# A change to a kernel

A Trainium2 kernel in Tile. Each change is traced through the code before it is run; then its result is given, and at the end why.

## The inputs

From the reference program:

~~~python
D_MODEL = 1024
BATCH = 1
SEQ = 1024
DEPTH = 1
HEAD_DIM = 64
ATTN_Q_HEADS = D_MODEL // (2 * HEAD_DIM)
ATTN_KV_HEADS = ATTN_Q_HEADS // 4
ATTN_GROUP = ATTN_Q_HEADS // ATTN_KV_HEADS
ATTN_WIDTH = ATTN_Q_HEADS * HEAD_DIM
KV_WIDTH = ATTN_KV_HEADS * HEAD_DIM
WINDOW = 128
BLOCK = 128
ROPE_THETA = 500000.0
ROT_DIM = HEAD_DIM // 4
RWKV_HEADS = D_MODEL // (2 * HEAD_DIM)
RWKV_WIDTH = RWKV_HEADS * HEAD_DIM
DECAY_RANK = 64
ICLR_RANK = 64
GATE_RANK = 128
N_BRANCH = 2
D_FF = 4 * D_MODEL
PLE_DIM = 256
NORM_EPS = 1e-6
GN_EPS = 64e-5
O_Q = 0
O_K = O_Q + ATTN_WIDTH
O_V = O_K + KV_WIDTH
O_RWKV = O_V + KV_WIDTH
RWKV_COLS = 3 * RWKV_WIDTH + DECAY_RANK + ICLR_RANK + GATE_RANK
O_GATE = O_RWKV + RWKV_COLS
IN_COLS = O_GATE + N_BRANCH * D_MODEL
kernel_name = 'hybrid_swa_rwkv7_encoder'
_drawn_inputs = setup_inputs
def setup_inputs(seed: int = 0) -> dict:
    key = jax.random.key(seed)
    ks = jax.random.split(key, 32)
    f32 = jnp.float32
    L = DEPTH
    def nrm(k, shape, scale):
        return jax.random.normal(k, shape, f32) * scale
    def gain(k, shape):
        return 1.0 + 0.05 * jax.random.normal(k, shape, f32)
    return {
        'x': nrm(ks[0], (BATCH, SEQ, D_MODEL), 1.0),
        'p': nrm(ks[1], (DEPTH, BATCH, SEQ, PLE_DIM), 1.0),
        'norm_mix': gain(ks[2], (L, D_MODEL)),
        'w_in': nrm(ks[3], (L, D_MODEL, IN_COLS), D_MODEL ** -0.5),
        'shift_mu': jax.random.uniform(ks[4], (L, RWKV_COLS), f32),
        'q_norm': gain(ks[5], (L, HEAD_DIM)),
        'k_norm': gain(ks[6], (L, HEAD_DIM)),
        'sink': nrm(ks[7], (L, ATTN_Q_HEADS), 0.5),
        'w0': jax.random.uniform(ks[8], (L, 2, RWKV_WIDTH), f32, minval=-6.0, maxval=1.0),
        'w2': nrm(ks[9], (L, 2, DECAY_RANK, RWKV_WIDTH), 0.1),
        'a0': nrm(ks[10], (L, 2, RWKV_WIDTH), 0.5),
        'a2': nrm(ks[11], (L, 2, ICLR_RANK, RWKV_WIDTH), ICLR_RANK ** -0.5),
        'g2': nrm(ks[12], (L, GATE_RANK, RWKV_WIDTH), GATE_RANK ** -0.5),
        'k_k': 0.85 + 0.05 * jax.random.normal(ks[13], (L, RWKV_WIDTH), f32),
        'k_a': gain(ks[14], (L, RWKV_WIDTH)),
        'r_k': nrm(ks[15], (L, 2, RWKV_HEADS, HEAD_DIM), 0.1),
        'lnx_w': gain(ks[16], (L, RWKV_WIDTH)),
        'lnx_b': nrm(ks[17], (L, RWKV_WIDTH), 0.02),
        'w_up_attn': nrm(ks[18], (L, ATTN_WIDTH, D_MODEL), ATTN_WIDTH ** -0.5),
        'w_up_rwkv': nrm(ks[19], (L, RWKV_WIDTH, D_MODEL), RWKV_WIDTH ** -0.5),
        'w_out': nrm(ks[20], (L, D_MODEL, D_MODEL), D_MODEL ** -0.5),
        'norm_ffn': gain(ks[21], (L, D_MODEL)),
        'w_ff1': nrm(ks[22], (L, D_MODEL, D_FF), D_MODEL ** -0.5),
        'w_ff2': nrm(ks[23], (L, D_FF, D_MODEL), D_FF ** -0.5),
        'norm_ple': gain(ks[24], (L, D_MODEL)),
        'w_ple_gate': nrm(ks[25], (L, D_MODEL, D_MODEL), D_MODEL ** -0.5),
        'w_ple': nrm(ks[26], (L, PLE_DIM, D_MODEL), PLE_DIM ** -0.5),
    }
def setup_inputs(seed=0):
    import zlib
    import numpy as np
    out = dict(_drawn_inputs(seed))
    spreads = {}
    factors = {'q_norm': 8.0,
     'k_norm': 8.0,
     'sink': 8.0,
     'w2': 4.656,
     'k_k': 3.871,
     'k_a': 3.558,
     'lnx_w': 3.877,
     'lnx_b': 8.0,
     'norm_ple': 26.988}
    for name, (base, spread) in spreads.items():
        noise = np.random.default_rng([zlib.crc32(name.encode()), seed]).standard_normal(out[name].shape)
        drawn = base * np.exp(spread * noise) if base else spread * noise
        out[name] = __import__('jax').numpy.asarray(drawn.astype(out[name].dtype))
    for name, factor in factors.items():
        out[name] = (out[name] * factor).astype(out[name].dtype)
    return out
~~~

## The kernel

This version passes the check below. Parts that the changes do not touch are left out, as marked.

~~~python
from contextlib import ExitStack
import numpy as np
import concourse.bass as bass
import concourse.tile as tile
from concourse import mybir
from concourse._compat import with_exitstack
F32 = mybir.dt.float32
F32R = mybir.dt.float32r
AF = mybir.ActivationFunctionType
ALU = mybir.AluOpType
AX = mybir.AxisListType
PSUM = bass.MemoryType.PSUM
DRAM = bass.MemoryType.DRAM
P = 128
T = 1024
DM = 1024
NT = T // P
KT = DM // P
C = 64
NCH = T // C
NP = 4
NH = 8
ND = 2
# ... lines 24 to 42 left out
NAT = (0, 1)
WQP = (0, 2, 4)
WQPIN = 8
N1AT = 5
# ... lines 47 to 54 stand in the diff
_n = 0
for _name, _w in (("mu", 14), ("w0", 8), ("a0", 8), ("k_k", 4), ("k_a", 4), ("r_k", 8), ("lnx_w", 4), ("lnx_b", 4)):
    PC[_name] = _n
    _n += _w
NPC = _n
def shape_constants():
    i = np.arange(P)
    one = np.zeros((P, P), np.float32)
    one[(i[:, None] // 64) == (i[None, :] // 64)] = 1.0
    gm = np.zeros((P, ND, P), np.float32)
# ... lines 65 to 72 left out
    inv = np.power(np.float32(500000.0), -np.arange(8, dtype=np.float32) * np.float32(2.0) / np.float32(16))
# ... lines 74 to 109 left out
def block_kernel(ctx: ExitStack, tc: tile.TileContext, I: dict, out: bass.AP):
    nc = tc.nc
    def pool(stack, name, bufs=1, **kw):
        return stack.enter_context(tc.tile_pool(name=name, bufs=bufs, reuse_waits="tile", **kw))
    G = pool(ctx, "glob")
    DR = pool(ctx, "dram", space=DRAM)
    def const(name, shape):
        t_ = G.tile(shape, F32, name=name)
        nc.sync.dma_start(t_, I[name])
        return t_
    ra_d = DR.tile([ND, NCH, P, NP, P], F32, name="ra_d")
    bk_d = DR.tile([ND, NCH, P, NP, P], F32, name="bk_d")
    v_d = DR.tile([T, NH * 64], F32, name="v_d")
    sg_d = DR.tile([P, T], F32, name="sg_d")
    bv_d = DR.tile([NP, P, T], F32, name="bv_d")
    at_d = DR.tile([P, NP, T], F32, name="at_d")
    g_d = DR.tile([2 * KT, P, T], F32, name="g_d")
    mg_d = DR.tile([KT, P, T], F32, name="mg_d")
    x1_d = DR.tile([T, DM], F32, name="x1_d")
    hid_d = {r: DR.tile([FF // P // 2, P, 512], F32, name="hid_" + r) for r in ("A11", "A12", "A22", "S1", "S2", "S3", "S4")}
# ... lines 130 to 135 stand in the diff
        ms = pl.tile([P, width], F32, name="ms", tag="rs_ms")
        nc.vector.tensor_scalar(out=ms, in0=ss, scalar1=1.0 / n, scalar2=eps, op0=ALU.mult, op1=ALU.add)
        r = pl.tile([P, width], F32, name="rstd", tag="rs_r")
        nc.gpsimd.tensor_tensor(out=r, in0=ms, in1=neghalf.broadcast_to([P, width]), op=ALU.pow)
        return r
    def after(ins, prev):
        tc.add_manual_dep(
            ins.ins, prev.ins.name,
            mybir.DependencyInfo(mybir.DependencyClass.NoSync, mybir.DependencyReason.DATA),
            reason="keep_in_program_order")
    def split(hi, lo, src, lo_eng=None, pin=False):
        a = nc.scalar.copy(hi, src)
        b = (lo_eng or nc.vector).tensor_tensor(out=lo, in0=src, in1=hi.bitcast(F32), op=ALU.subtract)
        if pin:
            tc.keep_in_program_order(a)
            tc.keep_in_program_order(b)
    def load_w(pl, tag, src, n, bufs=2, sbufs=2, lo_eng=None, stag=None, parts=1, stages=()):
        k = src.shape[1]
        hi = pl.tile([P, k, n], F32R, name="whi", tag=tag + "_hi", bufs=bufs)
        lo = pl.tile([P, k, n], F32R, name="wlo", tag=tag + "_lo", bufs=bufs)
        step = k // parts
        for i in range(0, k, step):
            spl, stg, sb = stages[(i // step) % len(stages)] if stages else (pl, stag or tag + "_st", sbufs)
            st = spl.tile([P, step, n], F32, name="wst", tag=stg, bufs=sb)
# ... lines 160 to 173 stand in the diff
        n = len(pairs)
        for i, (ah, al, bh, bl) in enumerate(pairs):
            nc.tensor.matmul(ps, ah, bh, start=(i == 0), stop=False)
            nc.tensor.matmul(ps, ah, bl, start=False, stop=False)
            nc.tensor.matmul(ps, al, bh, start=False, stop=(i == n - 1))
    def norm_tile(pl, xt, gain, t, parts=1, pin=False, tag="nt_xs", **kw):
        xs = pl.tile([P, DM], F32, name="xs", tag=tag, **kw)
        ss = pl.tile([P, 1], F32, name="ss", tag="nt_ss")
# ... lines 182 to 191 left out
    def transpose_steps(pp, tag, xs, hi_of, lo_of, nk=KT, bufs=2, pin=False):
        for q in range(0, nk, 4):
            w = min(4, nk - q)
            tp = pp.tile([P, 4, P], F32, name="tp", tag=tag, bufs=bufs)
# ... lines 196 to 200 left out
        for _ in transpose_steps(*a, **kw):
# ... lines 202 to 206 left out
    Hh, Hl = [None, None], [None, None]
    for i, ph in ((1, PH1), (0, PH0)):
        Hh[i] = ph.tile([P, KT, 512], F32R, name=f"hh{i}")
        Hl[i] = ph.tile([P, KT, 512], F32R, name=f"hl{i}")
    w_in = I["w_in"].rearrange("(k p) n -> p k n", p=P)
    def proj_steps(c0):
        hi, lo = load_w(PW, "w", w_in[:, :, c0:c0 + P], P, parts=2)
        for h in range(2):
            ps = PMM.tile([P, 512], F32, name="mm", tag="mm", bufs=2)
            mm3(ps, [(hi[:, k, :], lo[:, k, :], Hh[h][:, k, :], Hl[h][:, k, :]) for k in range(KT)])
# ... lines 217 to 228 stand in the diff
            yield
    QW = pool(sQ, "wqkv")
    PMM = pool(sMM, "psA", space=PSUM, side="right")
    with ExitStack() as s0:
# ... lines 233 to 239 left out
        def load_wq(k, eng):
            st = QW.tile([P, 768], F32, name="wqs", bufs=3) if k not in (3, 4) else QW.tile([P, 768], F32, name="wqs", tag="qkv", bufs=2)
            eng.dma_start(st, w_in[:, k, 0:768])
            hi = QW.tile([P, 768], F32R, name=f"wqh{k}")
            lo = QW.tile([P, 768], F32R, name=f"wql{k}")
# ... lines 245 to 247 left out
        ident = const("ident", [P, P])
# ... lines 249 to 278 left out
        parts = []
        def heads(t):
            q2, k4 = parts[t]
            for q in range(3):
                tp = PT0.tile([P, 4, P], F32, name="qtp", tag="tp0", bufs=2)
                for j in range(4):
                    src = q2[:, 4 * q + j, :, :] if q < 2 else k4[:, j // 2, j % 2, :, :]
# ... lines 286 to 318 left out
        for t in range(NT):
# ... lines 320 to 322 left out
            if t == NT - 1:
                sA.close()
                PW = pool(sW, "wA", side="right")
# ... lines 326 to 330 left out
            pss = [PT0.tile([P, 384], F32, name="psq", bufs=4) for _ in range(2)]
# ... lines 332 to 362 left out
            ps = PMM.tile([P, 512], F32, name="mm", tag="mm", bufs=2)
# ... lines 364 to 372 left out
        for _ in h6:
# ... lines 374 to 382 left out
        for _ in h7:
# ... lines 384 to 387 left out
    gmask = const("gmask", [P, ND, P])
# ... lines 389 to 391 left out
    one64_r = G.tile([P, P], F32R, name="one64_r")
    Dt = G.tile([P, ND, NP, NCH], F32, name="Dt")
    def col(name, j):
        return pc[:, PC[name] + j:PC[name] + j + 1]
    with ExitStack() as s1:
        A1 = pool(s1, "prep")
        PX = pool(s1, "psx", space=PSUM)
        one = A1.tile([P, P], F32, name="one", tag="kk", bufs=1)
# ... lines 400 to 427 left out
        def shifted(c0, mi, pss=None, pin=False):
# ... lines 429 to 438 left out
            sm = A1.tile([P, T], F32, name="sm", bufs=1)
# ... lines 440 to 465 left out
        def sums2(w, src):
# ... lines 467 to 476 left out
            pss = []
# ... lines 478 to 483 left out
        def add_bonus(p, rk, vz):
# ... lines 485 to 488 left out
            for q in range(2):
                tp = PX.tile([P, 4, P], F32, name="vtp", tag="px", bufs=6)
# ... lines 491 to 504 left out
        def proj_with(c0, hooks):
            hi, lo = load_w(PW, "w", w_in[:, :, c0:c0 + P], P, parts=2)
            pss, i = [], 0
            for h in range(2):
                ps = PMM.tile([P, 512], F32, name="mm", tag="mm", bufs=2)
# ... lines 510 to 516 left out
        for p in range(NP):
# ... lines 518 to 537 left out
            for d in range(ND):
# ... lines 539 to 543 left out
                Lc = th.rearrange("p (c t) -> p c t", t=C)
# ... lines 545 to 558 left out
                def ch(x):
# ... lines 560 to 574 left out
                else:
                    nc.vector.scalar_tensor_tensor(out=rk, in0=kd, scalar=col("r_k", NP + p), in1=rk, op0=ALU.mult, op1=ALU.add)
                    nc.vector.tensor_tensor(out=rk, in0=rk, in1=rz, op=ALU.mult)
                nc.sync.dma_start(ra_d[d, :, :, p, :].rearrange("c q x -> q c x"), ra.rearrange("q c a t -> q c (a t)"))
                nc.sync.dma_start(bk_d[d, :, :, p, :].rearrange("c q x -> q c x"), bk.rearrange("q c a t -> q c (a t)"))
            bonus = add_bonus(p, rk, vz)
# ... lines 581 to 589 stand in the diff
        nc.sync.dma_start(V, va_d.rearrange("(t q) c -> q t c", q=P))
        A3 = A2
        sink = A3.tile([P, NH], F32, name="sink")
        getattr(nc, BQ).dma_start(sink, I["qkn"][:, 640:648].partition_broadcast(P))
        nsink = A3.tile([P, NH], F32, name="nsink")
        nc.vector.tensor_scalar_mul(nsink, sink, -1.0)
        for n in range(NT):
            qT = A3.tile([P, NH, P], F32R, name="qT", bufs=2)
            nc.gpsimd.dma_start(qT, qT_d[n])
            k0, k1 = max(n - 1, 0), min(n + 2, NT)
            nk = k1 - k0
            b0 = k0 - (n - 1)
            pTs = []
            for kv in range(2):
# ... lines 604 to 606 left out
                sums = A3.tile([P, 4], F32, name="sums", bufs=2)
                es = A3.tile([P, 4], F32, name="es", bufs=2)
                sm = A3.tile([P, 4, 3 * P], F32, name="smk", bufs=2)
                for h in range(4):
# ... lines 611 to 613 left out
                    nc.vector.tensor_tensor_reduce(
                        out=sm[:, h, 0:nk * P], in0=sc, in1=band[:, b0:b0 + nk, :].rearrange("p b t -> p (b t)"), scale=1.0,
                        scalar=-3.0e38, op0=ALU.add, op1=ALU.max, accum_out=mx[:, h:h + 1])
                nc.vector.scalar_tensor_tensor(out=nm, in0=mx, scalar=-0.125, in1=nsink[:, hs], op0=ALU.mult, op1=ALU.min)
                nc.vector.tensor_tensor(out=es, in0=sink[:, hs], in1=nm, op=ALU.add)
                nc.scalar.activation(out=es, in_=es, func=AF.Exp)
                for h in range(4):
                    nc.scalar.activation(out=sm[:, h, 0:nk * P], in_=sm[:, h, 0:nk * P], func=AF.Exp, scale=0.125, bias=nm[:, h:h + 1],
                                         accum_out=sums[:, h:h + 1])
                nc.vector.tensor_tensor(out=es, in0=es, in1=sums, op=ALU.add)
                nc.vector.reciprocal(es, es)
# ... lines 625 to 631 stand in the diff
                    if h % 2 == 0:
                        nc.vector.tensor_copy(pT[:, 0:nk, h, :], pt[:, 0:nk, :])
                    else:
                        nc.scalar.copy(pT[:, 0:nk, h, :], pt[:, 0:nk, :])
            po = PA.tile([P, 4, P], F32, name="po", tag="po", bufs=1)
            for j in range(nk):
                for kv in range(2):
                    nc.tensor.matmul(po[kv * 64:kv * 64 + 64], V[:, k0 + j, kv * 64:kv * 64 + 64], pTs[kv][:, j, :, :], start=(j == 0), stop=(j == nk - 1))
# ... lines 640 to 648 stand in the diff
    PB = pool(sPB, "psB", space=PSUM)
    sR, sE, sU = ExitStack(), ExitStack(), ExitStack()
# ... lines 651 to 657 stand in the diff
        UA = epi["UA"] = pool(sU, "ua", side="right")
        for h in range(2):
            hs = slice(512 * h, 512 * h + 512)
            aTh = UA.tile([P, NP, 512], F32R, name="aTh", tag="aTh", bufs=1)
            aTl = UA.tile([P, NP, 512], F32R, name="aTl", tag="aTl", bufs=1)
            for k in range(NP):
                at = UA.tile([P, 512], F32, name="atl", tag="mgt", bufs=2)
                nc.sync.dma_start(at, at_d[:, k, hs])
                split(aTh[:, k, :], aTl[:, k, :], at)
            for m in range(KT):
                st = UA.tile([P, NP, P], F32, name="wust", tag="wu_st", bufs=2)
                for a in range(2):
                    nc.sync.dma_start(st[a * 64:a * 64 + 64], wua[a][:, :, m * P:(m + 1) * P])
                hi = UA.tile([P, NP, P], F32R, name="wuhi", tag="wu_hi", bufs=3)
                lo = UA.tile([P, NP, P], F32R, name="wulo", tag="wu_lo", bufs=3)
                split(hi, lo, st, nc.gpsimd)
# ... lines 674 to 680 stand in the diff
    filler = beside()
    def fill(n=1 << 30):
        for _ in range(n):
            if next(filler, 0) == 0:
                break
    def tset(ap, e):
        v = ap.rearrange("q (a t) -> q a t", a=4)
        return v[:, 1:3, :] if e == 0 else v[:, 0::3, :]
# ... lines 689 to 694 stand in the diff
        rw[e] = (rwh, rwl)
        if e == 0:
            epi["g2"] = E_.tile([P, 512], F32, name="g2")
            nc.sync.dma_start(epi["g2"], I["g2"])
            epi["eps"] = E_.tile([P, 1], F32, name="gne")
            nc.vector.memset(epi["eps"], GN_EPS)
        def parts2(p, src):
            hi, lo = (r.rearrange("q p (a t) -> q p a t", a=2)[:, p] for r in (rwh, rwl))
            split(hi, lo, src)
# ... lines 704 to 711 stand in the diff
        lv = E_.tile([P, NP, 2, 256], F32, name="lv", bufs=1)
        yvs = [tset(y[:, p, :], e) for p in range(NP)]
        yparts, sparts = {}, {}
        for p in range(NP + 2):
            if p > 1:
                last_ln = nc.scalar.activation(out=lv[:, p - 2], in_=mean2(sparts.pop(p - 2)), func=AF.Ln, bias=epi["eps"])
            if 0 < p <= NP:
                yv = yvs[p - 1]
                nc.vector.tensor_tensor(out=yv, in0=yv, in1=mean2(yparts.pop(p - 1)), op=ALU.subtract)
# ... lines 721 to 725 left out
            yield
        for p in range(NP):
# ... lines 728 to 731 left out
            a = nc.scalar.activation(out=rs, in_=lv[:, p], func=AF.Exp, scale=-0.5)
            if EXPIN[e]:
                after(a, last_ln)
# ... lines 735 to 956 stand in the diff
    sX, sO, sPF = ExitStack(), ExitStack(), ExitStack()
    wov = I["w_out"].rearrange("(k p) n -> p k n", p=P)
    wo = {}
    wur = I["w_up_rwkv"].rearrange("(k p) n -> p k n", p=P)
    mTh, mTl = [None, None], [None, None]
    UA = epi["UA"]
    def up_rwkv(e):
        mTh[e] = AC[e].tile([P, KT, 512], F32R, name=f"mh{e}", tag="ab0", bufs=1)
        mTl[e] = AC[e].tile([P, KT, 512], F32R, name=f"ml{e}", tag="ab1", bufs=1)
        for m in range(KT):
            hi, lo = load_w(UA, "wu", wur[:, :, m * P:(m + 1) * P], P, bufs=3, sbufs=2)
            g = UA.tile([P, 2, 256], F32, name="g1t", tag="g1t", bufs=2)
            nc.sync.dma_start(g, tset(g_d[KT + m], e))
# ... lines 970 to 976 stand in the diff
            nc.vector.scalar_tensor_tensor(out=g, in0=g, scalar=1.0, in1=ps, op0=ALU.add, op1=ALU.mult)
            nc.vector.tensor_tensor(out=g, in0=g, in1=mg, op=ALU.add)
            split(mTh[e][:, m, :], mTl[e][:, m, :], g.rearrange("q a t -> q (a t)"))
            yield
    ep, up = epilogue(1), up_rwkv(0)
    for i in range(EPUP[0]):
        next(ep)
    for i, _ in enumerate(up):
        for _ in range(EPUP[1 + i]):
            next(ep, None)
    for _ in ep:
        pass
# ... lines 989 to 994 stand in the diff
    WOS = pool(sWS, "wos")
    def load_wo1(n):
        wo[n] = load_w(WO1, f"wo{n}", wov[:, :, 256 * n:256 * n + 256], 256, bufs=1, parts=2, stages=[(WOS, "wo_st", 3)])
    up = up_rwkv(1)
    for m in range(KT + 1):
# ... lines 1000 to 1002 left out
        next(up, None)
# ... lines 1004 to 1018 left out
    PT = pool(sPF, "psT", space=PSUM, side="right")
# ... lines 1020 to 1032 left out
    def w1_op(p, r):
        st = wraw[p]
        A = {(i, j): st[:, i, 4 * j:4 * j + 4, :] for i in range(2) for j in range(2)}
# ... lines 1036 to 1044 left out
            nc.vector.tensor_tensor(out=s4, in0=A[0, 1], in1=wsum[p, "S2"], op=ALU.subtract)
        src_ = wsum[p, r] if r[0] == "S" else A[int(r[1]) - 1, int(r[2]) - 1]
        hi = W1.tile([P, 4, P], F32R, name="w1h", tag="h" + r, bufs=1)
        lo = W1.tile([P, 4, P], F32R, name="w1l", tag="l" + r, bufs=1)
        split(hi, lo, src_)
        wop[p, r] = hi, lo
    with ExitStack() as s7:
# ... lines 1052 to 1054 left out
        def out_proj(i, ns):
# ... lines 1056 to 1058 left out
            for n in ns:
                nsl = slice(256 * n, 256 * n + 256)
                hi, lo = wo[n]
                ps = PF.tile([P, 256], F32, name="mmo", tag="ff2", bufs=3)
# ... lines 1063 to 1084 left out
        def nf_quads(i):
            for q in range(2):
                tp = PT.tile([P, 4, P], F32, name="tp", tag="tpf", bufs=2)
# ... lines 1088 to 1118 left out
        (_, b12), (_, b22) = nf_quads(4 + j)
# ... lines 1120 to 1134 left out
    SUMS = {"A11": "B11", "S2": "T2", "S1": "T1", "A12": "B21", "S3": "T3", "S4": "B22", "A22": "T4"}
    def bank():
        return PG.tile([P, 512], F32, name="ff1ps", tag="w", bufs=6)
    def product(ps, p, r, start=True):
        ah, al = wop[p, r]
        bh, bl = right[SUMS[r]]
# ... lines 1141 to 1143 left out
    def tmp(name, bufs=1):
# ... lines 1145 to 1247 left out
        hi, lo = (pl.tile([P, 512], F32R, name=x_, bufs=bufs) for x_ in names)
# ... lines 1249 to 1266 left out
    def acc(shape=(P, 512), name="ff2ps"):
        return PH.tile(list(shape), F32, name=name, tag="acc", bufs=8)
    def sum_of(op, a_, b_, out_=None):
        o_ = F2.tile([P, 512], F32, name="tmp", bufs=2) if out_ is None else out_
# ... lines 1271 to 1325 left out
        tl_ = [[F2.tile([P, 4, P], F32R, name="hp", tag=g, bufs=NR2) for g in gs] for gs in (("sh", "sl"), ("th", "tl"))]
# ... lines 1327 to 1329 left out
    for ip, (lr_, rr_, bs, fresh) in enumerate(PRODS):
# ... lines 1331 to 1375 left out
        if ip == 3:
            sB11.close()
            PLEW = pool(sP, "plew")
# ... lines 1379 to 1396 left out
        (pph, ppl), hp = nxt
        nxt = [None, None]
        xv, rows = tok(k)
# ... lines 1400 to 1438 left out
    arrays, I = {}, {}
# ... lines 1440 to 1442 left out
        I[name] = nc.dram_tensor(f"in_{name}_dram", a.shape, mybir.dt.from_np(a.dtype), kind="ExternalInput").ap()
# ... lines 1444 to 1448 left out
~~~

## The check

Each version is built for the chip and then run in the instruction-level simulator with its race detector on. The run must end, and the outputs must be finite and agree with the reference within bounds. A version can fail by a data race, a semaphore race, a deadlock, NaN or inf, wrong values, a read of memory that it has not written, or a refusal by the build. The simulator fills memory that was never written with NaN and refuses most reads of bytes that still belong to an earlier tile. Tile gives a tile its slot at its first write; tiles of one tag take their slots in the order in which the code first writes them, while other ready work may be reordered; a deadlock over slots is found when the kernel is built. The race detector takes semaphore waits and drains, with what follows from them, as order. Queue order serves between TensorE's matmuls and transposes, except in the row-tile case below; on another engine it does not order a compute instruction's write after an earlier compute instruction's read, whatever the distance. It also counts as data races, when nothing orders them, two engines on one PSUM bank and 32-partition quadrant, reads included; two matmuls from different row tiles of one tiling mode into one bank and quadrant; and two Pool instructions in which different Q7 cores both read or both write the same 16 partitions, the cores being counted from each operand's start partition. A wait on an engine's compute instruction covers its earlier compute instructions. Most reads of SBUF or PSUM bytes last written under another tensor's name are refused, padding included.

## Change 1, to the kernel above

~~~diff
--- before.py
+++ after.py
@@ -47,8 +47,10 @@
 SQPIN = (1, 2, 3, 4, 5, 6, 7)
 TPB = 2
 F0 = (28, 28, 28, 28, 40)
-FILL = (96, 2, 0, 2, 7, 12, 6)
-WARM = (1, 1, 3)
+FILL0 = 24
+FILL = (9, 9, 15)
+FILLQ = 8
+QOFF_AT = 4
 GN_EPS = 64e-5
 W_SCALE = -0.5 * float(np.exp(np.float64(-0.5)))
 PC = {}
@@ -130,6 +132,7 @@
     kT_d = DR.tile([P, 2, 2, T], F32R, name="kT_d")
     qT_d = DR.tile([NT, P, NH, P], F32R, name="qT_d")
     va_d = DR.tile([T, P], F32, name="va_d")
+    zi_d = DR.tile([P, 32, 64], F32, name="zi_d")
     neghalf = G.tile([P, 1], F32, name="neghalf")
     nc.vector.memset(neghalf, -0.5)
     def rstd_of(pl, ss, n, width, eps):
@@ -160,14 +163,16 @@
             nc.sync.dma_start(st, src[:, i:i + step])
             split(hi[:, i:i + step], lo[:, i:i + step], st, lo_eng or nc.gpsimd)
         return hi, lo
-    def mm3_steps(ps, pairs):
+    def mmo(*a, **kw):
+        tc.keep_in_program_order(nc.tensor.matmul(*a, **kw))
+    def mm3_steps(ps, pairs, mm=nc.tensor.matmul):
         n = len(pairs)
         for i, (ah, al, bh, bl) in enumerate(pairs):
-            nc.tensor.matmul(ps, ah, bh, start=(i == 0), stop=False)
+            mm(ps, ah, bh, start=(i == 0), stop=False)
             yield
-            nc.tensor.matmul(ps, ah, bl, start=False, stop=False)
+            mm(ps, ah, bl, start=False, stop=False)
             yield
-            nc.tensor.matmul(ps, al, bh, start=False, stop=(i == n - 1))
+            mm(ps, al, bh, start=False, stop=(i == n - 1))
             if i < n - 1:
                 yield
     def mm3(ps, pairs):
@@ -217,12 +222,12 @@
             yield ps
     def proj(c0):
         return list(proj_steps(c0))
-    def gates(h):
+    def gates(h, mm=nc.tensor.matmul):
         for m in range(2 * KT):
             c0 = O_GATE + m * P
             hi, lo = load_w(PW, "w", w_in[:, :, c0:c0 + P], P, parts=2)
             ps = PMM.tile([P, 512], F32, name="gmm", tag="mm", bufs=2)
-            yield from mm3_steps(ps, [(hi[:, k, :], lo[:, k, :], Hh[h][:, k, :], Hl[h][:, k, :]) for k in range(KT)])
+            yield from mm3_steps(ps, [(hi[:, k, :], lo[:, k, :], Hh[h][:, k, :], Hl[h][:, k, :]) for k in range(KT)], mm)
             th = PW.tile([P, 512], F32, name="gth", tag="gth", bufs=2)
             nc.scalar.activation(out=th, in_=ps, func=AF.Tanh, scale=0.5)
             nc.sync.dma_start(g_d[m, :, 512 * h:512 * h + 512], th)
@@ -581,9 +586,90 @@
         fill0(NP - 1, 4)
         for _ in bonus:
             pass
+    NB = 4
+    own = [slice(0, 64), slice(64, 128)]
+    oth = [slice(64, 128), slice(0, 64)]
+    def chunk(s, d):
+        return s if d == 0 else NCH - 1 - s
+    def zi_tile(pl, name):
+        z = pl.tile([P, 32, 64], F32, name=name, bufs=1)
+        nc.gpsimd.memset(z[32:64, :, 0:32], 0.0)
+        nc.gpsimd.memset(z[64:96, :, 32:64], 0.0)
+        return z
+    def low_products(pl, ps_of, b, mm):
+        lt = pl.tile([P, 32, 64], F32, name="lt", bufs=1)
+        for ci in range(NB):
+            s = NB * b + ci
+            la, lb = ([pl.tile([P, NP, 64], F32, name=n, bufs=3) for _ in range(ND)] for n in ("la", "lb"))
+            for d in range(ND):
+                nc.sync.dma_start(la[d], ra_d[d, chunk(s, d)][:, :, 0:64])
+                nc.sync.dma_start(lb[d], bk_d[d, chunk(s, d)][:, :, 64 * d:64 * d + 64])
+            pss = [ps_of([P, NP, 64], "lps") for _ in range(2)]
+            for j in range(NP):
+                for q in range(2):
+                    for d in range(ND):
+                        e = q ^ d
+                        rows = slice(64 * e, 64 * e + 64)
+                        l_, r_ = (lb, la) if d == 0 else (la, lb)
+                        mm(pss[e][own[d], j, :], l_[d][rows, j, :], r_[d][rows, j, :], start=True, stop=True)
+            for e in range(2):
+                nc.scalar.copy(lt[:, 8 * ci + e:8 * ci + 8:2, :], pss[e])
+        return lt
+    def inverse(pl, lt):
+        Lc = pl.tile([P, 32, 32], F32, name="Lc", tag="inv", bufs=3)
+        for r0 in range(0, P, 32):
+            k = r0 // 32 % 2
+            nc.scalar.copy(Lc[r0:r0 + 32].rearrange("s t p -> s p t"), lt[r0:r0 + 32, :, 32 * k:32 * k + 32])
+        Lp = pl.tile([P, 32, 32], F32, name="Lp", tag="inv", bufs=3)
+        nc.vector.transpose(out=Lp, in_=Lc)
+        Z = pl.tile([P, 32, 32], F32, name="Z", tag="inv", bufs=3)
+        nc.gpsimd.memset(Z, 0.0)
+        nc.gpsimd.memset(Z.rearrange("p r c -> p (r c)")[:, ::33], 1.0)
+        tmp = pl.tile([P, 256], F32, name="tmp", bufs=1)
+        for t in range(31):
+            n, m = 31 - t, t + 1
+            tv = tmp[:, 0:n * m].rearrange("p (n m) -> p n m", m=m)
+            nc.vector.tensor_tensor(
+                out=tv, in0=Lp[:, t + 1:32, t:t + 1].broadcast_to([P, n, m]),
+                in1=Z[:, t:t + 1, 0:m].broadcast_to([P, n, m]), op=ALU.mult)
+            nc.vector.tensor_tensor(out=Z[:, t + 1:32, 0:m], in0=Z[:, t + 1:32, 0:m], in1=tv, op=ALU.add)
+        Zn = pl.tile([P, 32, 32], F32, name="Zn", tag="inv", bufs=3)
+        Zt = pl.tile([P, 32, 32], F32, name="Zt", tag="inv", bufs=3)
+        nc.vector.transpose(out=Zn.rearrange("r p c -> r c p"), in_=Z.rearrange("p r c -> p c r"))
+        nc.vector.transpose(out=Zt.rearrange("c p r -> c r p"), in_=Z)
+        return Zn, Zt
+    def inverse_off(pl, ps_of, lt, zz, zi, mm, between):
+        Zn, Zt = zz
+        g = [slice(32 * k, 32 * k + 32) for k in range(4)]
+        Q = pl.tile([P, 32, 32], F32, name="Q", tag="inv", bufs=3)
+        qss = [ps_of([P, 16, 32], "qps") for _ in range(2)]
+        for i in range(32):
+            for r in (0, 2):
+                mm(qss[i // 16][g[r + 1], i % 16, :], lt[g[r], i, 32:64], Zn[g[r], i, :], start=True, stop=True)
+        for hp, qs in enumerate(qss):
+            for r in (1, 3):
+                nc.scalar.copy(Q[g[r], 16 * hp:16 * hp + 16, :], qs[g[r]])
+        for r0, src_ in ((0, Zt), (32, Zt), (64, Zn), (96, Zn)):
+            k = r0 // 32 % 2
+            nc.scalar.copy(zi[r0:r0 + 32, :, 32 * k:32 * k + 32], src_[r0:r0 + 32])
+        between()
+        qss = [ps_of([P, 16, 32], "qps") for _ in range(2)]
+        for i in range(32):
+            mm(qss[i // 16][g[0], i % 16, :], Q[g[1], i, :], Zt[g[1], i, :], start=True, stop=True)
+            mm(qss[i // 16][g[3], i % 16, :], Zt[g[3], i, :], Q[g[3], i, :], start=True, stop=True)
+        for hp, qs in enumerate(qss):
+            nc.scalar.copy(zi[g[0], 16 * hp:16 * hp + 16, 32:64], qs[g[0]])
+            nc.scalar.copy(zi[g[3], 16 * hp:16 * hp + 16, 0:32], qs[g[3]])
+    sI0 = ExitStack()
+    BI0 = pool(sI0, "inv0")
     with ExitStack() as s2:
         A2 = pool(s2, "att")
         PA = pool(s2, "psatt", space=PSUM)
+        def ps_att(shape, name):
+            return PA.tile(shape, F32, name=name, tag="tp", bufs=3)
+        zi0 = zi_tile(BI0, "zi")
+        lt0 = low_products(BI0, ps_att, 0, nc.tensor.matmul)
+        zz0 = inverse(BI0, lt0)
         band = A2.tile([P, 3, P], F32, name="band")
         getattr(nc, BQ).dma_start(band, I["band"])
         V = A2.tile([P, NT, P], F32, name="V")
@@ -625,7 +711,10 @@
                 pT = A3.tile([P, 3, 4, P], F32, name="pT", bufs=3)
                 pTs.append(pT)
                 for h in range(4):
-                    nc.vector.tensor_scalar_mul(sm[:, h, 0:nk * P], sm[:, h, 0:nk * P], es[:, h:h + 1])
+                    if h % 2:
+                        nc.scalar.activation(out=sm[:, h, 0:nk * P], in_=sm[:, h, 0:nk * P], func=AF.Copy, scale=es[:, h:h + 1])
+                    else:
+                        nc.vector.tensor_scalar_mul(sm[:, h, 0:nk * P], sm[:, h, 0:nk * P], es[:, h:h + 1])
                     pt = PA.tile([P, 3, P], F32, name="pt", tag="tp", bufs=3)
                     for j in range(nk):
                         nc.tensor.transpose(pt[:, j, :], sm[:, h, j * P:(j + 1) * P], ident)
@@ -640,9 +729,13 @@
             at = A3.tile([P, 4, P], F32, name="at", bufs=1)
             nc.scalar.copy(at, po)
             nc.sync.dma_start(at_d[:, :, n * P:(n + 1) * P], at)
+            if n == QOFF_AT:
+                inverse_off(BI0, ps_att, lt0, zz0, zi0, nc.tensor.matmul, lambda: None)
+                nc.sync.dma_start(zi_d, zi0)
         with tc.high_priority(offset=-LOW):
             for _ in gates0:
                 pass
+    sI0.close()
     sH0.close()
     y = PY.tile([P, NP, T], F32, name="y", tag="yk")
     sB, sPB, sM = ExitStack(), ExitStack(), ExitStack()
@@ -651,7 +744,7 @@
     epi = {}
     wua = I["w_up_attn"].rearrange("(a k p) n -> a p k n", a=2, p=64)
     def beside():
-        yield from gates(1)
+        yield from gates(1, mmo)
         sW.close()
         sH1.close()
         epi["RWA"] = pool(sR, "rwA", side="right")
@@ -674,7 +767,7 @@
                 g = UA.tile([P, 512], F32, name="gta", tag="g1t", bufs=2)
                 nc.sync.dma_start(g, g_d[m, :, hs])
                 ps = PMM.tile([P, 512], F32, name="uaps", tag="mm", bufs=2)
-                yield from mm3_steps(ps, [(hi[:, k, :], lo[:, k, :], aTh[:, k, :], aTl[:, k, :]) for k in range(NP)])
+                yield from mm3_steps(ps, [(hi[:, k, :], lo[:, k, :], aTh[:, k, :], aTl[:, k, :]) for k in range(NP)], mmo)
                 nc.vector.scalar_tensor_tensor(out=g, in0=g, scalar=1.0, in1=ps, op0=ALU.add, op1=ALU.mult)
                 nc.sync.dma_start(mg_d[m, :, hs], g)
                 yield
@@ -689,6 +782,7 @@
     rw = [None, None]
     def epilogue(e):
         E_ = epi["E"]
+        mm = mmo if e == 0 else nc.tensor.matmul
         rp = epi["RWA"] if e == 0 else epi["UA"]
         rwh = rp.tile([P, NP, 512], F32R, name=f"rwh{e}", tag="aTh", bufs=1)
         rwl = rp.tile([P, NP, 512], F32R, name=f"rwl{e}", tag="aTl", bufs=1)
@@ -704,8 +798,8 @@
             return hi, lo
         def mean2(parts):
             ps = PB.tile([P, 2, 256], F32, name="mups", tag="gps", bufs=2)
-            nc.tensor.matmul(ps, one64_r, parts[0], start=True, stop=False)
-            nc.tensor.matmul(ps, one64_r, parts[1], start=False, stop=True)
+            mm(ps, one64_r, parts[0], start=True, stop=False)
+            mm(ps, one64_r, parts[1], start=False, stop=True)
             return ps
         sge = E_.tile([P, 2, 256], F32, name="sge", bufs=1)
         nc.sync.dma_start(sge, tset(sg_d, e))
@@ -735,222 +829,167 @@
             nc.vector.tensor_tensor(out=rs, in0=yv, in1=rs, op=ALU.mult)
             nc.vector.scalar_tensor_tensor(out=rs, in0=rs, scalar=col("lnx_w", p), in1=bv, op0=ALU.mult, op1=ALU.add)
             ps = PB.tile([P, 2, 256], F32, name="gps2", tag="gps", bufs=2)
-            nc.tensor.matmul(ps, epi["g2"][:, p * P:(p + 1) * P], sge, start=True, stop=True)
+            mm(ps, epi["g2"][:, p * P:(p + 1) * P], sge, start=True, stop=True)
             nc.vector.scalar_tensor_tensor(out=rs, in0=rs, scalar=col("lnx_b", p), in1=ps, op0=ALU.add, op1=ALU.mult)
             split(rwh[:, p, :], rwl[:, p, :], rs.rearrange("q a t -> q (a t)"))
             yield
-    NB = 4
     AC = [None, None]
-    AC[1] = pool(sM, "act1")
     AC[0] = pool(sM, "act0")
     B = pool(sB, "chunks")
     sBI = ExitStack()
-    BP = pool(sBI, "prod")
+    BP = pool(sB, "prod")
     BI = pool(sBI, "inv")
-    gm = [[AC[i].tile([P, NB, NH, P], F32, name=f"gm{i}{d}", tag=f"ab{d}", bufs=1) for d in range(ND)] for i in range(2)]
+    gm = [AC[0].tile([P, NB, NH, P], F32, name=f"gm{d}", tag=f"ab{d}", bufs=1) for d in range(ND)]
+    zi = [zi_tile(B, f"zi{i}") for i in range(2)]
+    nc.sync.dma_start(zi[0], zi_d)
     Sb = [[B.tile([P, ND, 2, 2, 64], F32, name=f"Sb{g}{i}") for i in range(2)] for g in range(2)]
-    for t_ in Sb[0] + Sb[1]:
+    Wt = [B.tile([P, ND, 4, 64], F32, name=f"Wt{g}") for g in range(2)]
+    rms = [BP.tile([P, 2, NP, P], F32, name=f"rm{i}") for i in range(2)]
+    for t_ in Sb[0] + Sb[1] + Wt + rms:
         nc.gpsimd.memset(t_, 0.0)
     Sc = [None, None]
-    own = [slice(0, 64), slice(64, 128)]
-    oth = [slice(64, 128), slice(0, 64)]
+    ch_ra, ch_tm, ch_uv = {}, {}, {}
+    def ps_gps(shape, name):
+        return PB.tile(shape, F32, name=name, tag="gps", bufs=2)
     def products(s, d):
-        b, ci = divmod(s, NB)
-        c = s if d == 0 else NCH - 1 - s
-        r_ = BP.tile([P, NP, P], F32, name="rap", bufs=2)
-        nc.sync.dma_start(r_, ra_d[d, c])
+        c = chunk(s, d)
+        rm = rms[d]
+        for q in range(2):
+            nc.sync.dma_start(rm[own[q], q], ra_d[d, c][own[q]])
         b_ = BP.tile([P, NP, P], F32, name="bkp", bufs=2)
         nc.sync.dma_start(b_, bk_d[d, c])
-        pss = [PB.tile([P, NP, P], F32, name="gps", tag="gps", bufs=2) for _ in range(2)]
-        for j in range(NP):
-            for q in range(2):
-                rows = slice(q * 64, q * 64 + 64)
-                tc.keep_in_program_order(
-                    nc.tensor.matmul(pss[q][:, j, :], b_[rows, j, :], r_[rows, j, :], start=True, stop=True))
-            fill(WARM[1])
-        for q in range(2):
+        for h in range(2):
+            ps = ps_gps([P, 2, 2, P], "gps")
+            for j in range(2):
+                mmo(ps[:, j], b_[:, 2 * h + j, :], rm[:, :, 2 * h + j, :], start=True, stop=True)
             nc.vector.tensor_tensor(
-                out=gm[b % 2][d][:, ci, q::2, :], in0=pss[q],
-                in1=gmask[:, d, :].unsqueeze(1).broadcast_to([P, NP, P]), op=ALU.mult)
-    zs = {}
-    def inverse(b):
-        gp = [gm[b % 2][d].rearrange("s c h t -> s (c h) t") for d in range(ND)]
-        Lp = BI.tile([P, 32, 32], F32, name="Lp", tag="inv", bufs=3)
-        for d in range(ND):
-            for k in range(2):
-                r0 = d * 64 + k * 32
-                src = gp[d][r0:r0 + 32, :, k * 32:k * 32 + 32].rearrange("s p t -> s t p")
-                dst = Lp[r0:r0 + 32] if d == 0 else Lp[r0:r0 + 32].rearrange("p s t -> p t s")
-                nc.vector.transpose(out=dst, in_=src)
-        Z = BI.tile([P, 32, 32], F32, name="Z", tag="inv", bufs=3)
-        nc.gpsimd.memset(Z, 0.0)
-        nc.gpsimd.memset(Z.rearrange("p r c -> p (r c)")[:, ::33], 1.0)
-        tmp = BI.tile([P, 256], F32, name="tmp")
-        for t in range(31):
-            n, m = 31 - t, t + 1
-            tv = tmp[:, 0:n * m].rearrange("p (n m) -> p n m", m=m)
-            nc.vector.tensor_tensor(
-                out=tv, in0=Lp[:, t + 1:32, t:t + 1].broadcast_to([P, n, m]),
-                in1=Z[:, t:t + 1, 0:m].broadcast_to([P, n, m]), op=ALU.mult)
-            nc.vector.tensor_tensor(out=Z[:, t + 1:32, 0:m], in0=Z[:, t + 1:32, 0:m], in1=tv, op=ALU.add)
-        Zn = BI.tile([P, 32, 32], F32, name="Zn", tag="inv", bufs=3)
-        Zt = BI.tile([P, 32, 32], F32, name="Zt", tag="inv", bufs=3)
-        nc.vector.transpose(out=Zn.rearrange("r p c -> r c p"), in_=Z.rearrange("p r c -> p c r"))
-        nc.vector.transpose(out=Zt.rearrange("c p r -> c r p"), in_=Z)
-        for d in range(ND):
-            src = Zt if d == 0 else Zn
-            for k in range(2):
-                rows = slice(d * 64 + k * 32, d * 64 + k * 32 + 32)
-                nc.scalar.copy(gp[d][rows, :, k * 32:k * 32 + 32], src[rows])
-        zs[b] = (Zn, Zt)
-    def inverse_off(b):
-        gp = [gm[b % 2][d].rearrange("s c h t -> s (c h) t") for d in range(ND)]
-        Zn, Zt = zs[b]
-        f_l, b_l = slice(0, 32), slice(96, 128)
-        f_q, b_q = slice(32, 64), slice(64, 96)
-        Q = BI.tile([P, 32, 32], F32, name="Q", tag="inv", bufs=3)
-        for hp in range(2):
-            qs = PB.tile([P, 16, 32], F32, name="qps", tag="gps", bufs=2)
-            for j in range(16):
-                i = 16 * hp + j
-                mm = nc.tensor.matmul(qs[f_q, j, :], gp[0][f_l, i, 32:64], Zn[f_l, i, :], start=True, stop=True)
-                if i == 0:
-                    tc.keep_in_program_order(mm)
-                nc.tensor.matmul(qs[b_q, j, :], gp[1][b_l, i, 0:32], Zt[b_l, i, :], start=True, stop=True)
-                if j % 4 == 3:
-                    fill(WARM[2])
-            nc.scalar.copy(Q[f_q, 16 * hp:16 * hp + 16, :], qs[f_q])
-            nc.scalar.copy(Q[b_q, 16 * hp:16 * hp + 16, :], qs[b_q])
-        for hp in range(2):
-            qs = PB.tile([P, 16, 32], F32, name="qps", tag="gps", bufs=2)
-            for j in range(16):
-                i = 16 * hp + j
-                nc.tensor.matmul(qs[f_l, j, :], Q[f_q, i, :], Zt[f_q, i, :], start=True, stop=True)
-                nc.tensor.matmul(qs[b_l, j, :], Q[b_q, i, :], Zn[b_q, i, :], start=True, stop=True)
-                if j % 4 == 3:
-                    fill(WARM[2])
-            nc.scalar.copy(gp[0][f_l, 16 * hp:16 * hp + 16, 32:64], qs[f_l])
-            nc.scalar.copy(gp[1][b_l, 16 * hp:16 * hp + 16, 0:32], qs[b_l])
-    ch_ra, ch_tm, ch_uv = {}, {}, {}
+                out=gm[d][:, s % NB, 4 * h:4 * h + 4, :], in0=ps.rearrange("p j q t -> p (j q) t"),
+                in1=gmask[:, d, :].unsqueeze(1).broadcast_to([P, 4, P]), op=ALU.mult)
     def operands(s):
-        cd = (s, NCH - 1 - s)
         for d in range(ND):
             r_ = B.tile([P, NP, P], F32, name="rac", bufs=4)
-            nc.sync.dma_start(r_, ra_d[d, cd[d]])
+            nc.sync.dma_start(r_, ra_d[d, chunk(s, d)])
+            if s > 0:
+                for j in range(NP):
+                    nc.scalar.activation(out=r_[:, j, :], in_=r_[:, j, :], func=AF.Copy, scale=Dt[:, d, j, s - 1:s])
             b_ = B.tile([P, NP, P], F32, name="bkc", bufs=2)
-            nc.sync.dma_start(b_, bk_d[d, cd[d]])
-            tp = PB.tile([P, NP, P], F32, name="tmps", tag="gps", bufs=2)
+            nc.sync.dma_start(b_, bk_d[d, chunk(s, d)])
+            tp = ps_gps([P, NP, P], "tmps")
             for q in range(NP):
-                nc.tensor.transpose(tp[:, q, :], b_[:, q, :], ident)
-            t_ = B.tile([P, NH, 64], F32, name="tm", bufs=4)
+                tc.keep_in_program_order(nc.tensor.transpose(tp[:, q, :], b_[:, q, :], ident))
+            t_ = B.tile([P, NH, 64], F32, name="tm", bufs=3)
             nc.scalar.copy(t_, tp.rearrange("p q (h j) -> p (q h) j", h=2))
             ch_ra[s, d], ch_tm[s, d] = r_, t_
         for g in range(2):
             UV = B.tile([P, ND, 4, 64], F32, name=f"UV{g}", bufs=2)
             for d in range(ND):
-                nc.sync.dma_start(UV[oth[d], d], v_d[cd[d] * C:(cd[d] + 1) * C, 256 * g:256 * g + 256].rearrange("t (h i) -> t h i", i=64))
+                c = chunk(s, d)
+                nc.sync.dma_start(UV[oth[d], d], v_d[c * C:(c + 1) * C, 256 * g:256 * g + 256].rearrange("t (h i) -> t h i", i=64))
                 nc.gpsimd.memset(UV[own[d], d], 0.0)
             ch_uv[s, g] = UV
-    def w_part(s, g):
-        ci, gs, h0, UV = s % NB, gm[(s // NB) % 2], 4 * g, ch_uv[s, g]
-        wp = PB.tile([P, 4, 64], F32, name="wps", tag="ch", bufs=3)
-        for h in range(4):
+    def wa_part(s):
+        wp = PB.tile([P, 2, 4, 64], F32, name="wps", bufs=1)
+        for g in range(2):
+            for h in range(4):
+                for d in range(ND):
+                    mmo(wp[own[d], g, h, :], gm[d][:, s % NB, 4 * g + h, 0:64], ch_uv[s, g][:, d, h, :],
+                        start=g + h == 0, stop=s == 0, skip_group_check=True)
+        return wp
+    def wb_part(s, wp):
+        for g in range(2):
+            if s > 0:
+                for q in range(2):
+                    for d in range(ND):
+                        mmo(wp[own[d], g, 2 * q:2 * q + 2, :], ch_ra[s, d][:, 2 * g + q, 0:64], Sb[g][1 - s % 2][:, d, q, :, :],
+                            start=False, stop=True, skip_group_check=True)
+            nc.vector.tensor_copy(Wt[g][own[0], 0], wp[own[0], g])
+            nc.scalar.copy(Wt[g][own[1], 1], wp[own[1], g])
+    def u_part(s):
+        up = PB.tile([P, 2, 4, 64], F32, name="ups", bufs=1)
+        for g in range(2):
+            for h in range(4):
+                for d in range(ND):
+                    mmo(up[own[d], g, h, :], zi[s // NB % 2][:, 8 * (s % NB) + 4 * g + h, :], Wt[g][:, d, h, :], start=True, stop=True)
+            UV = ch_uv[s, g]
+            nc.vector.tensor_copy(UV[own[0], 0], up[own[0], g])
+            nc.scalar.copy(UV[own[1], 1], up[own[1], g])
+    def s_part(s):
+        sp = PB.tile([P, 2, ND, 2, 64], F32, name="sps", bufs=1)
+        for g in range(2):
             for d in range(ND):
-                nc.tensor.matmul(
-                    wp[own[d], h, :], gs[d][:, ci, h0 + h, 0:64], UV[:, d, h, :],
-                    start=(h == 0), stop=(s == 0), skip_group_check=True)
-        if s > 0:
-            for q in range(2):
-                for d in range(ND):
-                    nc.tensor.matmul(
-                        wp[own[d], 2 * q:2 * q + 2, :], ch_ra[s, d][:, 2 * g + q, 0:64], Sb[g][1 - s % 2][:, d, q, :, :],
-                        start=False, stop=True, skip_group_check=True)
-        Wt = B.tile([P, 4, 64], F32, name=f"Wt{g}", bufs=1)
-        nc.vector.tensor_copy(Wt, wp)
-        return Wt
-    def u_part(s, g, Wt):
-        ci, gs, h0, UV = s % NB, gm[(s // NB) % 2], 4 * g, ch_uv[s, g]
-        up = PB.tile([P, 4, 64], F32, name="ups", tag="ch", bufs=3)
-        for h in range(4):
+                for h in range(4):
+                    mmo(sp[own[h % 2], g, d, h // 2, :], ch_tm[s, d][:, 4 * g + h, :], ch_uv[s, g][:, d, h, :], start=True, stop=True)
+            dec = Dt[:, :, 2 * g:2 * g + 2, s].unsqueeze(3).broadcast_to([P, ND, 2, 64])
+            Tc = sp[:, g]
+            if s > 0:
+                Tc = B.tile([P, ND, 2, 64], F32, name=f"Tc{g}")
+                nc.vector.tensor_tensor(out=Tc, in0=sp[:, g], in1=Sc[g], op=ALU.add)
+            S2 = Sb[g][s % 2]
+            nc.scalar.copy(S2[own[0], :, :, 0, :], Tc[own[0]])
+            nc.vector.tensor_copy(S2[own[1], :, :, 1, :], Tc[own[1]])
+            if s < NCH - 2:
+                Sc[g] = B.tile([P, ND, 2, 64], F32, name=f"Sc{g}", bufs=2)
+                (nc.gpsimd if s > 0 else nc.vector).tensor_tensor(out=Sc[g], in0=Tc, in1=dec, op=ALU.mult)
+    def y_part(s):
+        yp = PB.tile([P, 2, ND, 2, C], F32, name="yps", bufs=1)
+        for g in range(2):
             for d in range(ND):
-                nc.tensor.matmul(up[own[d], h, :], gs[d][own[d], ci, h0 + h, 0:64], Wt[own[d], h, :], start=True, stop=True)
-        nc.vector.tensor_copy(UV[own[0], 0], up[own[0]])
-        nc.scalar.copy(UV[own[1], 1], up[own[1]])
-    def s_part(s, g):
-        h0, UV = 4 * g, ch_uv[s, g]
-        sp = PB.tile([P, ND, 2, 64], F32, name="sps", tag="ch", bufs=3)
+                for q in range(2):
+                    os = [yp[own[e], g, d, q, :] for e in range(2)]
+                    if s > 0:
+                        for e in range(2):
+                            mmo(os[e], Sb[g][1 - s % 2][:, d, q, e, :], ch_ra[s, d][:, 2 * g + q, 64:128], start=True, stop=False)
+                    for e in range(2):
+                        mmo(os[e], ch_uv[s, g][:, d, 2 * q + e, :], gm[d][:, s % NB, 4 * g + 2 * q + e, 64:128], start=(s == 0), stop=True)
         for d in range(ND):
-            for h in range(4):
-                rows = slice((h % 2) * 64, (h % 2) * 64 + 64)
-                nc.tensor.matmul(sp[rows, d, h // 2, :], ch_tm[s, d][:, h0 + h, :], UV[:, d, h, :], start=True, stop=True)
-        S2 = Sb[g][s % 2]
-        dec = Dt[:, :, 2 * g:2 * g + 2, s].unsqueeze(3).broadcast_to([P, ND, 2, 64])
-        Tc = sp
-        if s > 0:
-            Tc = B.tile([P, ND, 2, 64], F32, name=f"Tc{g}", bufs=1)
-            nc.vector.tensor_tensor(out=Tc, in0=sp, in1=Sc[g], op=ALU.add)
-        for q in range(2):
-            rows = slice(q * 64, q * 64 + 64)
-            nc.vector.tensor_tensor(out=S2[rows, :, :, q, :], in0=Tc[rows], in1=dec[rows], op=ALU.mult)
-        Sc[g] = B.tile([P, ND, 2, 64], F32, name=f"Sc{g}", bufs=2)
-        (nc.gpsimd if s > 0 else nc.vector).tensor_tensor(out=Sc[g], in0=Tc, in1=dec, op=ALU.mult)
-    def y_part(s, g):
-        ci, gs, h0, UV = s % NB, gm[(s // NB) % 2], 4 * g, ch_uv[s, g]
-        cd = (s, NCH - 1 - s)
-        yp = PB.tile([P, ND, 2, C], F32, name="yps", tag="yp", bufs=1)
-        for d in range(ND):
-            for q in range(2):
-                os = [yp[e * 64:e * 64 + 64, d, q, :] for e in range(2)]
-                if s > 0:
-                    for e in range(2):
-                        nc.tensor.matmul(os[e], Sb[g][1 - s % 2][:, d, q, e, :], ch_ra[s, d][:, 2 * g + q, 64:128], start=True, stop=False)
-                for e in range(2):
-                    nc.tensor.matmul(os[e], UV[:, d, 2 * q + e, :], gs[d][:, ci, h0 + 2 * q + e, 64:128], start=(s == 0), stop=True)
-        for d in range(ND):
-            yo = y[:, 2 * g:2 * g + 2, cd[d] * C:(cd[d] + 1) * C]
+            c = chunk(s, d)
+            yo = y[:, :, c * C:(c + 1) * C].rearrange("p (g q) t -> p g q t", g=2)
             if s < NCH // 2:
-                nc.scalar.copy(yo, yp[:, d])
+                nc.scalar.copy(yo, yp[:, :, d])
             else:
-                nc.vector.tensor_tensor(out=yo, in0=yo, in1=yp[:, d], op=ALU.add)
-    ahead = {0: (4, 5), 1: (6, 7), 2: (8, 9), 3: (10,), 4: (11,), 6: (12, 13), 7: (14,), 8: (15,)}
-    for s in range(NB):
+                nc.vector.tensor_tensor(out=yo, in0=yo, in1=yp[:, :, d], op=ALU.add)
+    lts, zzs = {}, {}
+    def start_inverse(b):
+        lts[b] = low_products(BI, ps_gps, b, mmo)
+        zzs[b] = inverse(BI, lts[b])
+    def end_inverse(b):
+        inverse_off(BI, ps_gps, lts[b], zzs[b], zi[b % 2], mmo, lambda: fill(FILLQ))
+    start_inverse(1)
+    operands(0)
+    for s in range(2):
         for d in range(ND):
             products(s, d)
-    inverse(0)
-    operands(0)
-    fill(FILL[0])
-    inverse_off(0)
+            fill(FILL0 // 4)
+    wb_part(0, wa_part(0))
     ep = None
     for s in range(NCH):
-        b, ci = divmod(s, NB)
-        todo = [(t, d) for t in ahead.get(s, ()) for d in range(ND)]
-        def between(k):
-            for _ in range(min(2 if len(todo) > 2 else 1, len(todo))):
-                products(*todo.pop(0))
-            fill(FILL[k + (0 if s < NCH // 2 else 3)])
-        Wts = [w_part(s, g) for g in range(2)]
-        between(1)
-        for g in range(2):
-            u_part(s, g, Wts[g])
-            fill(WARM[0])
-        between(2)
-        if s < NCH - 1:
-            for g in range(2):
-                s_part(s, g)
+        more = s + 2 < NCH
+        if more:
+            products(s + 2, 0)
+        fill(FILL[0] if more else 2 * FILL[0])
+        u_part(s)
+        if s + 1 < NCH:
             operands(s + 1)
-        for g in range(2):
-            y_part(s, g)
-        between(3)
-        if s in (1, 4, 8):
-            inverse({1: 1, 4: 2, 8: 3}[s])
-        if ci == NB - 1 and s + 1 < NCH:
-            inverse_off(b + 1)
+        fill(FILL[1])
+        if s + 1 < NCH:
+            s_part(s)
+        y_part(s)
+        wp = wa_part(s + 1) if s + 1 < NCH else None
+        if more:
+            products(s + 2, 1)
+        fill(FILL[2] if more else 2 * FILL[2])
+        if s % NB == 2 and s // NB < 3:
+            end_inverse(s // NB + 1)
+            if s // NB < 2:
+                start_inverse(s // NB + 2)
         if s == 11:
             sBI.close()
             epi["E"] = pool(sE, "epi")
             ep = epilogue(0)
         for _ in range(EPS_AT[s - 12] if s > 11 else 0):
             next(ep)
+        if s + 1 < NCH:
+            wb_part(s + 1, wp)
     for _ in ep:
         pass
     fill()
@@ -970,7 +1009,7 @@
             mg = UA.tile([P, 2, 256], F32, name="mgt", tag="mgt", bufs=2)
             nc.sync.dma_start(mg, tset(mg_d[m], e))
             if m % 2:
-                ps = PB.tile([P, 2, 256], F32, name="mmc", tag="ch", bufs=3) if e == 0 else PF.tile([P, 2, 256], F32, name="mmc", tag="ff1", bufs=3)
+                ps = PB.tile([P, 2, 256], F32, name="mmc", tag=("wps", "ups", "sps")[m // 2 % 3], bufs=1) if e == 0 else PF.tile([P, 2, 256], F32, name="mmc", tag="ff1", bufs=3)
             else:
                 ps = PMM.tile([P, 2, 256], F32, name="mmc", tag="mm", bufs=2)
             mm3(ps, [(hi[:, k, :], lo[:, k, :], rw[e][0][:, k, :], rw[e][1][:, k, :]) for k in range(NP)])
@@ -989,6 +1028,7 @@
     sE.close()
     sB.close()
     sPB.close()
+    AC[1] = pool(sM, "act1")
     PF = pool(sPF, "psF", space=PSUM)
     WO1 = pool(sO, "wo1")
     sWS = ExitStack()
~~~

### Trace

1. The diff in order:
   - Constants FILL, FILL0, FILLQ and QOFF_AT.
   - A DRAM tile `zi_d`.
   - `mmo` and an `mm` argument in `mm3_steps` and `gates`.
   - `zi_tile`, `low_products`, `inverse` and `inverse_off`, now on their own tiles (`zi`, `lt`, tag `inv`, bufs 3).
   - Pool `inv0` and PSUM tag `tp` in attention. Half of the softmax scalings move to ScalarE.
   - `zi_d` is stored at n == 4. `epilogue` uses `mm`.
   - The scan has a single `gm`, two `zi`, padded `rms` and `Wt`, and PSUM tags gps×2, wps, ups, sps, yps. The decay moves into `r_`, and `tm` goes to bufs 3.
   - `mmc` takes the tags wps/ups/sps. `AC[1]` is opened later.

2. Who writes `zi`? `zi_tile` zeroes [32:64, 0:32] and [64:96, 32:64]. The copies fill [0:32, 0:32], [32:64, 32:64], [64:96, 0:32] and [96:128, 32:64]. The last copies fill [0:32, 32:64] and [96:128, 0:32]. That makes eight blocks of eight, so the DMA to `zi_d` reads only written bytes, and `zi[0]` is then wholly loaded.

3. Is `lt` complete and in head order? With `e = q ^ d`, each e receives both d for every j. The copy to `8*ci+e:8*ci+8:2` places index 8ci+2j+e, which `u_part` reads as `8*(s%NB)+4g+h`. Bank `pss[e]` takes only row tile 64e, so no two row tiles meet in a bank and quadrant.

4. Algebra of the inverse. Forward, `Lc[s,t,p]` becomes `Lp[p,t,s]`. Backward, the product is stored with t on partitions, and the transpose gives `Lp[p,s,t]`, the layout that the removed code built. The loop reads only rows t+1:32 of column t, so the missing mask does not enter. Off-diagonal block forward: Q = L21·Z11 on g1, then `Q[g1]ᵀ Zt[g1]` = (Z22·L21·Z11)ᵀ on g0. Backward: `lt[g2, 32:64]ᵀ Zn[g2]` gives Q on g3, then `Zt[g3]ᵀ Q[g3]` = Z2·Q, which is the Zn form that `zi[g3]` holds. Both agree. The values of `gmask` are in left-out lines; the old off-diagonal use is consistent with a mask of ones there.

5. Row tiles in `inverse_off`. In the first pair of banks quadrant 1 is fed from rows 0:32 and quadrant 3 from rows 64:96. In the second pair quadrant 0 is fed from 32:64 and quadrant 3 from 96:128. Each quadrant of each bank sees one row tile. Reuse of a bank waits for the ScalarE copies that read it.

6. Slots of `inv`, bufs 3: Lc 0, Lp 1, Z 2, Zn 0 after the Lc transpose, Zt 1 after the loop, Q 2 after both transposes of Z. `end_inverse(b)` stands before `start_inverse(b+1)`, so `lt` (bufs 1) is free as well.

7. `zi` lifetime. At s=2 batch 1 goes to `zi[1]`, first read at s=4. At s=6 batch 2 goes to `zi[0]`, last read at s=3. At s=10 batch 3 goes to `zi[1]`, last read at s=7. `sBI.close()` is at s=11, after all of it.

8. `gm` has one copy of four slots. `products(s+2)` writes slot (s+2)%4, last read at s-2. At s=0 slots 0 and 1 are filled before the loop, and slot 2 during it. The product head order is 4h+2j+q. `rms` is zeroed once, and the DMAs touch only `rm[own[q], q]`, so the other halves contribute exact zeros.

9. Accumulation in `wps`. The tile is 512 fp32, one bank. `start=g+h==0` fires once for each d, in quadrants 0-1 and then 2-3. The Trainium skill's PSUM page says `first_mm` clears the bits of the whole bank on the written quadrants, and a matmul without it overwrites where the bit is clear. So later regions overwrite, and `wb_part` adds. All of these use `mmo`, so the starting matmul stays first. The read of g=0 before the g=1 matmuls leaves the bits alone.

10. Does `yps` lose a partial sum? For each (g,d,q) the order is start e=0, start e=1, add e=0, add e=1. The two e lie in different quadrants, and the next start follows the adds, so no open group is cleared.

11. Decay. The old S2 was Tc·dec(s). The new S2 is Tc, and `r_` at s+1 is scaled by `Dt[:, d, j, s:s+1]`. S sits at partition 64e+k with pair j=2g+q, the same row and column as `r_`, so both products keep their value. `Sc` still carries dec. It is skipped at s=14, and the last `s_part` is s=14, so nothing reads the missing one. `wb_part(s+1)` reads `Sb[s%2]`, written in `s_part(s)`.

12. Is `tm` with bufs 3 a cycle? `operands(s+1)` stands before `s_part(s)`. At s=0 tm(0,0), tm(0,1) and tm(1,0) hold three slots; the copy to tm(1,1) waits for the readers of tm(0,0), the `s_part(0)` matmuls. Those need `UV` (earlier), bank sps, and for g=1 the release of the bank by the g=0 readers, which at s=0 include `nc.scalar.copy(S2[own[0]]...)`. That copy is not pinned and may be scheduled ahead of the tm(1,1) copy. The pinned PE instructions between are transposes, fills on tag `mm`, and `s_part`. The waiting gps tile blocks none of them, since gps is next taken after `s_part`. No cycle appears, provided that the pin orders only one engine's stream; the helper's definition is not printed.

13. Filler progress. Taking 24 steps for each of 16 gates gives 384. Through s=9: 24 + 330 + 16 = 370. Within s=10 the count passes 384. `epi["RWA"]` therefore exists before the first `next(ep)` at s=12.

14. Banks: PB has 2+1+1+1+1 = 6 and PMM 2, total 8. `mmc` for odd m uses wps, ups, sps, wps after the scan, each one bank.

15. Space. In the scan `act1` leaves (32 KiB). The growth is `zi` 16, inverse pool 27 against 13, prod 12 against 8, Wt +2, tm -2: a net of about +2 KiB. Attention gains about 35 KiB in `inv0`. The totals need left-out pools, so neither can be formed. Pool order: `act0`, `chunks`, `prod`, `inv`; `inv` closes, `epi` goes on top and closes first, then `sB`. `AC[1]` is made before `up_rwkv(1)` first runs.

16. Operand legality. `AF.Copy` with a [P,1] scale is an ACTIVATE with a pointer operand, which the Trainium skill's ScalarE page allows. Pool's `Sc` reads SBUF only, since VectorE does it at s=0 from PSUM. The reads of `wps` and `ups` by two engines are on different quadrants.

17. Forecast. The riskiest new access is the tm(s+1,1) copy placed before `s_part(s)`; it closes because the `s_part` matmuls are pinned after the transposes and do not need that copy. What remains is unseen space in attention and the scope of the pin. A pass is expected.

Verdict before the run: it passes the check (chance of passing: 77 in 100).

### Result

The version passed the check.

## Why change 1 passed

A near version failed with a data race:

~~~text
PsumBankConflict: PSUM bank conflict (core 0): PE WRITE(lps_3056) and the earlier PE WRITE(lps_3056) both use PSUM bank 0, partitions 0-31, and nothing orders them: the earlier instruction is PE instruction #1551 and engine PE is only synchronized with PE instructions through #1512. PSUM collision: two Tensor Engine matmuls from different row tiles (stationary operands at SBUF partitions 0 and 64, tiling mode 64x64) write the same PSUM bank quadrant (partitions 0-63 and 0-63) without ordering. The PE array runs different row tiles of one tiling mode concurrently; on trn2 this is NRT error 1004 (PSUM_COLLISION) at 4 or more fp32 columns per matmul and silently wrong sums at 1-2 columns.
[cut]
~~~

From that version to this one (the hunks that bear on the fault; one other is left out):

~~~diff
--- before.py
+++ after.py
@@ -605,14 +605,16 @@
                 nc.sync.dma_start(la[d], ra_d[d, chunk(s, d)][:, :, 0:64])
                 nc.sync.dma_start(lb[d], bk_d[d, chunk(s, d)][:, :, 64 * d:64 * d + 64])
-            ps = ps_of([P, NH, 64], "lps")
+            pss = [ps_of([P, NP, 64], "lps") for _ in range(2)]
             for j in range(NP):
                 for q in range(2):
                     for d in range(ND):
-                        rows = slice(64 * (q ^ d), 64 * (q ^ d) + 64)
+                        e = q ^ d
+                        rows = slice(64 * e, 64 * e + 64)
                         l_, r_ = (lb, la) if d == 0 else (la, lb)
-                        mm(ps[own[d], 2 * j + (q ^ d), :], l_[d][rows, j, :], r_[d][rows, j, :], start=True, stop=True)
-            nc.scalar.copy(lt[:, 8 * ci:8 * ci + 8, :], ps)
+                        mm(pss[e][own[d], j, :], l_[d][rows, j, :], r_[d][rows, j, :], start=True, stop=True)
+            for e in range(2):
+                nc.scalar.copy(lt[:, 8 * ci + e:8 * ci + 8:2, :], pss[e])
         return lt
-    def inverse(pl, lt, zi):
+    def inverse(pl, lt):
         Lc = pl.tile([P, 32, 32], F32, name="Lc", tag="inv", bufs=3)
         for r0 in range(0, P, 32):
@@ -636,7 +638,4 @@
         nc.vector.transpose(out=Zn.rearrange("r p c -> r c p"), in_=Z.rearrange("p r c -> p c r"))
         nc.vector.transpose(out=Zt.rearrange("c p r -> c r p"), in_=Z)
-        for r0, src_ in ((0, Zt), (32, Zt), (64, Zn), (96, Zn)):
-            k = r0 // 32 % 2
-            nc.scalar.copy(zi[r0:r0 + 32, :, 32 * k:32 * k + 32], src_[r0:r0 + 32])
         return Zn, Zt
     def inverse_off(pl, ps_of, lt, zz, zi, mm, between):
@@ -651,4 +650,7 @@
             for r in (1, 3):
                 nc.scalar.copy(Q[g[r], 16 * hp:16 * hp + 16, :], qs[g[r]])
+        for r0, src_ in ((0, Zt), (32, Zt), (64, Zn), (96, Zn)):
+            k = r0 // 32 % 2
+            nc.scalar.copy(zi[r0:r0 + 32, :, 32 * k:32 * k + 32], src_[r0:r0 + 32])
         between()
         qss = [ps_of([P, 16, 32], "qps") for _ in range(2)]
@@ -950,5 +952,5 @@
     def start_inverse(b):
         lts[b] = low_products(BI, ps_gps, b, mmo)
-        zzs[b] = inverse(BI, lts[b], zi[b % 2])
+        zzs[b] = inverse(BI, lts[b])
     def end_inverse(b):
         inverse_off(BI, ps_gps, lts[b], zzs[b], zi[b % 2], mmo, lambda: fill(FILLQ))
~~~

The easiest place to break is `low_products`, whose matmuls contract only 64 rows and so run in two row tiles, `rows = slice(64 * e, 64 * e + 64)`.

The near version put all heads into one `lps` tile, `[P, NH, 64]`: 8 × 64 fp32, one 2 KiB bank. For d = 0, q = 0 read rows 0-63 and q = 1 rows 64-127, and both wrote `own[0]`. The message names exactly that: stationary operands at partitions 0 and 64, mode 64x64, partitions 0-63 of bank 0. The rule is in the check's text and the message, and the Trainium skill's PSUM page agrees: queue order does not serve across row tiles of one tiling mode that write one bank and quadrant.

Now `pss[e][own[d], j, :]` gives each row tile its own tile, hence its own bank. The strided copy `lt[:, 8 * ci + e:8 * ci + 8:2, :]` restores the order 2j + e, and a reused bank waits for its copy.

The near version also copied the diagonal blocks inside `inverse`. `start_inverse(2)` at s = 2 would then overwrite `zi[0]` before `u_part(3)` reads it, and `start_inverse(3)` at s = 6 would overwrite `zi[1]` before s = 7: wrong values (not run). With the copies in `inverse_off`, these writes come at s = 6 and s = 10.

On a chip. No chip run of this version is shown, and a pass in the simulator leaves that open.

The trace in hindsight. The forecast was right. Step 3 decided it: "Bank `pss[e]` takes only row tile 64e" is the property whose absence failed the near version. Step 5 shows the same for `qps`, and step 7 gives the `zi` lifetimes that the moved copies depend on.

The recounts agree: 24 + 330 + 16 = 370 filler steps against 384, 6 + 2 = 8 banks, and a net scan growth of about 2 KiB.

Step 4 rested on the left-out `gmask` values, step 12 on the unprinted scope of `keep_in_program_order`, and step 15 on pool totals that are not printed. The pass settles for this build that space sufficed and no slot cycle arose, and that the unmasked off-diagonal block stays within the bounds.

To carry over. When matmuls contract fewer than 128 rows, list for each PSUM bank and quadrant the start rows of every stationary operand that writes it in one tiling mode, and allow only one row tile per mode unless a wait or an explicit drain stands between. When a double-buffered result is written in stages, check the earliest stage against the last read of the old batch.
